# A change to a kernel

A Trainium2 kernel in raw Bass. Each change is traced through the code before it is run; then its result is given, and at the end why.

## The inputs

From the reference program:

~~~python
D_MODEL = 1024
BATCH = 1
SEQ = 512
DEPTH = 1
MOBA_HEADS = 8
MOBA_HEAD_DIM = 64
MOBA_BLOCK = 256
MOBA_TOPK = 3
MOBA_Q_CHUNK = 16
MOBA_WIDTH = MOBA_HEADS * MOBA_HEAD_DIM
DIFF_HEADS = 4
DIFF_HEAD_DIM = 64
DIFF_Q_BLOCK = 128
DIFF_WIDTH = DIFF_HEADS * 2 * DIFF_HEAD_DIM
N_BRANCHES = 2
IN_COLS = 3 * MOBA_WIDTH + 3 * DIFF_WIDTH + N_BRANCHES * D_MODEL
D_FF = -(-8 * D_MODEL // (3 * 256)) * 256
NORM_EPS = 1e-6
SUBLN_EPS = 1e-5
ALIBI_MAX_BIAS = 8.0
NEG = -1e30
CHUNK = 64
N_MEM = 256
MEM_HEADS = 4
MEM_HEAD_DIM = D_MODEL // MEM_HEADS
MIX_WIDTH = D_MODEL
HG_WIDTH = MIX_WIDTH // 2
HG_HEADS = 4
HG_HEAD_DIM = HG_WIDTH // HG_HEADS
SB_WIDTH = MIX_WIDTH - HG_WIDTH
SB_HEADS = 8
SB_HEAD_DIM = SB_WIDTH // SB_HEADS
SB_BLOCK = 128
D_FF_2 = 2816
IN_COLS_2 = 4 * HG_WIDTH + 3 * SB_WIDTH
EPS = 1e-6
_drawn_inputs = setup_inputs
def setup_inputs(seed=0):
    out = dict(first_inputs(seed))
    for name, value in second_inputs(seed + 1).items():
        if name != "x":
            out[name + "_2"] = value
    return out
def setup_inputs(seed=0):
    import zlib
    import numpy as np
    out = dict(_drawn_inputs(seed))
    spreads = {}
    factors = {'lam_q1': 8.0,
     'ffn1_norm_2': 8.0,
     'mix_norm_2': 4.5,
     'hg_gnorm_2': 8.0,
     'sb_gnorm_2': 46.897,
     'mem_q_norm_2': 8.0,
     'mem_kv_norm_2': 8.0,
     'ffn2_norm_2': 25.719}
    for name, (base, spread) in spreads.items():
        noise = np.random.default_rng([zlib.crc32(name.encode()), seed]).standard_normal(out[name].shape)
        drawn = base * np.exp(spread * noise) if base else spread * noise
        out[name] = __import__('jax').numpy.asarray(drawn.astype(out[name].dtype))
    for name, factor in factors.items():
        out[name] = (out[name] * factor).astype(out[name].dtype)
    return out
~~~

## The kernel

This version passes the check below. Parts that the changes do not touch are left out, as marked.

~~~python
import math
from contextlib import ExitStack
import numpy as np
import concourse.bass as bass
from concourse import mybir
F32 = mybir.dt.float32
F32R = mybir.dt.float32r
U32 = mybir.dt.uint32
ALU = mybir.AluOpType
ACT = mybir.ActivationFunctionType
AX = mybir.AxisListType
P = 128
T = 512
D = 1024
KD = D // P
# ... lines 16 to 24 stand in the diff
LEVELS = (64, 32, 16, 8, 4, 2, 1)
EXPLOG = 6
AHEAD = 3
GROUPS = ((0, 3), (3, 1), (4, 1), (5, 1), (6, 1), (7, 1))
LO = [0, 128, 384, 768]
PO = [0, 512, 896, 1152]
def slopes():
    s = (2.0 ** (-8.0 * np.arange(1, 13) / 12)).astype(np.float32)
    diff = np.arange(4) * 3 + 2
    moba = np.setdiff1d(np.arange(12), diff)
    return [float(v) for v in s[moba]], [float(v) for v in s[diff]]
class Op:
    def __init__(self, queue, fn, waits, sem):
        self.queue, self.fn, self.sem = queue, fn, sem
        self.waits = [w for w in waits if w is not None]
        self.value = None
        self.awaited = sem is not None
        for w in self.waits:
            w.awaited = True
class Queues:
    def __init__(self):
        self.q = {n: [] for n in ("pe", "act", "dve", "pool", "sp")}
    def put(self, queue, fn, waits, sem=None):
        op = Op(queue, fn, waits, sem)
        self.q[queue].append(op)
        return op
    def pe(self, fn, *waits):
        return self.put("pe", fn, waits)
    def act(self, fn, *waits):
        return self.put("act", fn, waits)
    def dve(self, fn, *waits):
        return self.put("dve", fn, waits)
    def pool(self, fn, *waits):
        return self.put("pool", fn, waits)
    def dma(self, sem, fn, *waits, queue="sp"):
        return self.put(queue, fn, waits, sem)
    def number(self):
        count = {}
        for name, ops in self.q.items():
            for op in ops:
                if op.awaited:
                    key = op.sem if op.sem is not None else name
                    count[key] = count.get(key, 0) + (16 if op.sem is not None else 1)
                    op.value = (key, count[key])
        return count
    def play(self, eng, name, sems):
        seen = {}
        for op in self.q[name]:
# ... lines 73 to 77 left out
            ins = op.fn(eng)
            if op.value is not None:
                ins.then_inc(sems[op.value[0]], 16 if op.sem is not None else 1)
class Ring:
    def __init__(self, items):
        self.free = [(i, ()) for i in items]
    def take(self):
        return self.free.pop(0)
# ... lines 86 to 91 stand in the diff
        self.plan, self.used = plan, []
        self.Q = Queues()
        self.tiles = Ring(range(NTILE))
        self.banks = Ring(range(8))
        self.n_dma = self.n_split = 0
# ... lines 97 to 101 left out
        self.buf_free = {}
        self.explog_loaded = False
    def tile(self):
        i, w = self.tiles.take()
        return i, self.m["TS"][:, i, :], w
# ... lines 107 to 109 left out
    def load(self, dst, src, *waits, queue="sp"):
        self.n_small += 1
        return self.Q.dma(f"small{self.n_small}", lambda e: e.dma_start(dst, src), *waits, queue=queue)
# ... lines 113 to 117 left out
    def weight_dma(self):
        n = self.n_dma
        name, k0, kt, c0 = self.plan[n]
        src = self.dram[name].rearrange("(c p) n -> p c n", p=P)[:, k0:k0 + kt, c0:c0 + P]
        s = n % NRAW
        dst = self.m["RAW"][:, s, 0:kt, :]
        self.raw_dma[n] = self.Q.dma(f"raw{s}", lambda e: e.dma_start(dst, src), self.raw_free[s])
# ... lines 125 to 140 left out
    def mtile(self, name, k0, kt, c0, xh, xl, bk, cols, waits):
        return self.mtiles([(name, k0, kt, c0)], xh, xl, [(bk, waits)], cols, ahead=False)[0]
    def mtiles(self, specs, xh, xl, bks, cols, order=None, ahead=True):
        n = len(self.used)
        self.used += specs
        if self.plan is None:
            return [self.Q.pe(lambda e: None) for _ in specs]
        while self.n_split < min(len(self.plan), n + NSPL):
            self.weight_split()
        WH, WL = self.m["WH"], self.m["WL"]
        kt = specs[0][2]
        parts = [self.split.pop(n + i) for i in range(len(specs))]
        last = [None] * len(specs)
        order = list(order or range(kt))
        for k in order:
            (ah, oh), (al, ol) = xh(k), xl(k)
            for i, ((hi, lo), (bk, waits)) in enumerate(zip(parts, bks)):
                s = (n + i) % NSPL
                first = [hi, oh] + (list(waits) if k == order[0] else [])
                self.Q.pe(lambda e, k=k, s=s, bk=bk, ah=ah: e.matmul(bk[:, 0:cols], WH[:, s, k, :], ah, start=k == order[0], stop=False), *first)
                self.Q.pe(lambda e, k=k, s=s, bk=bk, ah=ah: e.matmul(bk[:, 0:cols], WL[:, s, k, :], ah, start=False, stop=False), lo)
                last[i] = self.Q.pe(lambda e, k=k, s=s, bk=bk, al=al: e.matmul(bk[:, 0:cols], WH[:, s, k, :], al, start=False, stop=k == order[-1]), ol)
        for i in range(len(specs)):
            self.spl_free[(n + i) % NSPL] = last[i]
        while ahead and self.n_split < min(len(self.plan), n + len(specs) + NSPL):
            self.weight_split()
        return last
    def split_tile(self, src, h, l, *waits):
        a = self.Q.act(lambda e: e.activation(h, src, ACT.Copy), *waits)
        b = self.Q.dve(lambda e: e.tensor_tensor(l, src, h.bitcast(F32), ALU.subtract), a, *waits)
        return a, b
    def square_add(self, acc, c, x, cols, *waits):
        Q = self.Q
# ... lines 174 to 180 left out
        add = Q.dve if c == KD - 1 else Q.pool
        op = add(lambda e: e.tensor_tensor(ap[:, 0:cols], ap[:, 0:cols], sq[:, 0:cols], ALU.add), s, prev)
        self.tiles.give(j, op)
        return i, ap, op
    def rstd(self, acc, ones, eps, cols=T):
        Q = self.Q
        i, ap, op = acc
        ones_op = self.ones if ones is self.m["onesD"] else self.const
        b, bk, bw = self.bank()
        mm = Q.pe(lambda e: e.matmul(bk[:, 0:cols], ones, ap[:, 0:cols], start=True, stop=True), op, ones_op, *bw)
# ... lines 191 to 199 left out
        p = Q.dve(lambda e: e.scalar_tensor_tensor(a[:, 0:cols], bk[:, 0:cols], eps, a[:, 0:cols], ALU.add, ALU.mult), p)
# ... lines 201 to 204 left out
    def feed(self, c, gcol, op):
        Q, m = self.Q, self.m
# ... lines 207 to 211 left out
        self.acc = self.square_add(self.acc if c else None, c, x, T, op)
        if c == KD - 1:
            self.R = None
    def norm(self):
        if self.R is None:
            self.R = self.rstd(self.acc, self.m["onesD"], 1e-6)
# ... lines 218 to 221 left out
    def constants(self):
        Q, m = self.Q, self.m
        ident = m["ident"]
        a = Q.pool(lambda e: e.memset(ident, 0.0))
        self.ident = Q.pool(lambda e: e.affine_select(out=ident, in_=ident, compare_op=ALU.not_equal, fill=1.0, base=0,
                                                      pattern=[[-1, P]], channel_multiplier=1), a)
        Q.pool(lambda e: e.memset(m["onesD"], 1.0 / D))
        Q.pool(lambda e: e.memset(m["eps"][:, 0:1], 4.0e-6))
        self.ones = Q.pool(lambda e: e.memset(m["eps"][:, 1:2], 4.0e-5))
    def more_constants(self):
        Q, m = self.Q, self.m
        blk = m["blk"]
        dm = m["Dm"]
        a = Q.pool(lambda e: e.iota(dm, [[1, T]], base=-384, channel_multiplier=-1, allow_small_or_imprecise_dtypes=True))
        self.dm = Q.pool(lambda e: e.affine_select(out=dm, in_=dm, compare_op=ALU.is_ge, fill=-1.0e33, base=384,
                                                   pattern=[[-1, T]], channel_multiplier=1), a)
        yield
        Q.pool(lambda e: e.memset(m["one128"], 1.0 / 128))
        Q.pool(lambda e: e.memset(m["negones"], -1.0))
        a = Q.pool(lambda e: e.memset(blk, 0.0))
        a = Q.pool(lambda e: e.memset(blk[0:64, 0:64], 1.0 / 64), a)
        a = Q.pool(lambda e: e.memset(blk[64:128, 64:128], 1.0 / 64), a)
        a = Q.pool(lambda e: e.memset(m["negtri"], -1.0), a)
        Q.pool(lambda e: e.affine_select(out=m["negtri"], in_=m["negtri"], compare_op=ALU.is_ge, fill=0.0, base=0,
                                         pattern=[[-1, P]], channel_multiplier=1), a)
# ... lines 247 to 255 stand in the diff
        for n, H in enumerate(LEVELS):
            yield
            mk = m["masks"][:, n, :]
            nb = P // (2 * H)
            a = Q.pool(lambda e, mk=mk: e.memset(mk, 1.0))
            for pattern, base, mult in (([[-2 * H, nb], [0, 2 * H]], 0, 1), ([[2 * H, nb], [0, 2 * H]], H - 1, -1),
                                        ([[0, nb], [1, 2 * H]], -H, 0)):
                v = mk.rearrange("p (m h) -> p m h", h=2 * H)
                a = Q.pool(lambda e, v=v, pattern=pattern, base=base, mult=mult: e.affine_select(
                    out=v, in_=v, compare_op=ALU.is_ge, fill=0.0, base=base, pattern=pattern, channel_multiplier=mult), a)
        for i in range(2):
            a = Q.pool(lambda e, i=i: e.memset(m["AT"][:, i, :], 0.0))
        self.const = a
    GAINS = (("norm_mix_pre_g", 8), ("norm_mix_post_g", 8), ("norm_ffn_pre_g", 8), ("norm_ffn_post_g", 8),
             ("ffn1_norm_2", 8), ("mix_norm_2", 8), ("mem_q_norm_2", 8), ("mem_kv_norm_2", 8), ("ffn2_norm_2", 8),
             ("final_norm_2", 8), ("diff_subln_g", 1), ("hg_gnorm_2", 4), ("sb_gnorm_2", 4))
    def first_gain(self):
        Q, m = self.Q, self.m
        i, t, w = self.tile()
        ld = self.load(t[0:KD, 0:P], self.dram["norm_mix_pre_g"].rearrange("l (c p) -> (l c) p", p=P), *w)
        b, bk, bw = self.bank()
        tr = Q.pe(lambda e: e.transpose(bk[:, 0:KD], t[0:KD, 0:P], m["ident"][0:KD, 0:KD]), self.ident, ld, *bw)
# ... lines 278 to 280 left out
    def small_loads(self):
        i, t, w = self.tile()
        row, loads, self.col = 0, [], {}
        for name, n in self.GAINS:
            self.col[name] = row
            if row:
                v = self.dram[name]
                src = v.rearrange("(c p) -> c p", p=P) if len(v.shape) == 1 else v.rearrange("l (c p) -> (l c) p", p=P)
                loads.append(self.load(t[row - KD:row - KD + n, 0:P], src, *w))
            row += n
        self.col["lb"] = row
        loads.append(self.load(t[row - KD:row, 0:P], self.dram["hg_lb_raw_2"].rearrange("l (c p) -> (l c) p", p=P), *w))
        self.lam = t[:, P:P + 256].rearrange("p (k f) -> p k f", k=4)
        self.lam_loads = [self.load(self.lam[:, k, :], self.dram[nm][0, :].partition_broadcast(P), *w)
                          for k, nm in enumerate(("lam_q1", "lam_k1", "lam_q2", "lam_k2"))]
        self.small_rows = (i, t, row, loads)
    def small_inputs(self):
        Q, m, G = self.Q, self.m, self.m["G"]
        i, t, row, loads = self.small_rows
        b, bk, bw = self.bank()
        tr = Q.pe(lambda e: e.transpose(bk[:, 0:row], t[0:row, 0:P], m["ident"][0:row, 0:row]), self.ident, *loads, *bw)
        self.gains = Q.dve(lambda e: e.tensor_copy(G[:, KD:KD + row], bk[:, 0:row]), tr)
        self.banks.give(b, self.gains)
    def small_terms(self):
        Q, m, G = self.Q, self.m, self.m["G"]
# ... lines 306 to 310 left out
        S = m["SM"]
        a = Q.dve(lambda e: e.tensor_tensor(S[:, 0:4], G[:, r:r + 4], G[:, r + 4:r + 8], ALU.max), a)
        a = Q.dve(lambda e: e.tensor_tensor(S[:, 4:8], G[:, r:r + 4], S[:, 0:4], ALU.subtract), a)
        a = Q.dve(lambda e: e.tensor_tensor(S[:, 8:12], G[:, r + 4:r + 8], S[:, 0:4], ALU.subtract), a)
        self.explog()
        a = Q.act(lambda e: e.activation(S[:, 4:12], S[:, 4:12], ACT.Exp), a)
        a = Q.dve(lambda e: e.tensor_tensor(S[:, 0:4], S[:, 4:8], S[:, 8:12], ALU.add), a)
        a = Q.dve(lambda e: e.reciprocal(S[:, 12:16], S[:, 0:4]), a)
        a = Q.dve(lambda e: e.tensor_tensor(S[:, 16:20], S[:, 4:8], S[:, 12:16], ALU.mult), a)
        a = Q.dve(lambda e: e.tensor_scalar(S[:, 20:24], S[:, 16:20], -1.0, 1.0, ALU.mult, ALU.add), a)
        a = Q.dve(lambda e: e.tensor_tensor(lam[:, 0, :], lam[:, 0, :], lam[:, 1, :], ALU.mult), a, *lw)
        a = Q.dve(lambda e: e.tensor_tensor(lam[:, 2, :], lam[:, 2, :], lam[:, 3, :], ALU.mult), a)
        a = Q.dve(lambda e: e.reduce_sum(S[:, 24:25], lam[:, 0, :], axis=AX.X), a)
        a = Q.dve(lambda e: e.reduce_sum(S[:, 25:26], lam[:, 2, :], axis=AX.X), a)
        self.tiles.give(self.small_rows[0], a)
        self.explog()
        a = Q.act(lambda e: e.activation(S[:, 26:28], S[:, 24:26], ACT.Exp), a)
        a = Q.dve(lambda e: e.tensor_tensor(S[:, 28:29], S[:, 27:28], S[:, 26:27], ALU.subtract), a)
        self.small = Q.dve(lambda e: e.tensor_scalar(S[:, 29:30], S[:, 28:29], -lam_init, None, ALU.add), a)
    def load_x(self):
# ... lines 331 to 333 left out
        for c in range(0, KD, 2):
# ... lines 335 to 338 left out
            lt.append((i, v, self.load(v, xd[:, :, c * P:(c + 2) * P], *w, *w2)))
            if self.plan is not None:
# ... lines 341 to 343 left out
        Q, m = self.Q, self.m
# ... lines 345 to 363 left out
    def load_mem(self):
        Q, m = self.Q, self.m
        md = self.dram["mem_2"].rearrange("b (i p) d -> p (b i) d", p=P)
        g0 = self.col["mem_kv_norm_2"]
        self.mh, self.ml, acc = [], [], None
        def load(c):
            i, t, w = self.tile()
            v = t.rearrange("p (i f) -> p i f", i=2)
            return i, v, self.load(v, md[:, :, c * P:(c + 2) * P], *w)
        ahead = load(0)
        yield
        for c in range(0, KD, 2):
            i, v, ld = ahead
            if c + 2 < KD:
                ahead = load(c + 2)
            b, bk, bw = self.bank()
            for a in range(2):
                for j in range(2):
                    tr = Q.pe(lambda e, a=a, j=j, bk=bk, v=v: e.transpose(
                        bk[:, (2 * a + j) * P:(2 * a + j + 1) * P], v[:, j, a * P:(a + 1) * P], m["ident"]), ld, self.ident, *bw)
            self.tiles.give(i, tr)
            parts = []
            for a in range(2):
                n = c + a
                x, g = bk[:, a * 256:(a + 1) * 256], m["G"][:, g0 + n:g0 + n + 1]
                h, l = m["MH"][:, n, :], m["ML"][:, n, :]
                oh = Q.act(lambda e, x=x, g=g, h=h: e.activation(h, x, ACT.Copy, scale=g), tr, self.gains)
                self.mh.append((h, oh))
                parts.append((x, g, h, l))
                acc = self.square_add(acc, n, x, 256, tr)
            read = Q.q["act"][-1]
            for x, g, h, l in parts:
                ol = Q.dve(lambda e, x=x, g=g, h=h, l=l: e.scalar_tensor_tensor(l, x, g, h.bitcast(F32), ALU.mult, ALU.subtract), read)
                self.ml.append((l, ol))
            self.banks.give(b, ol)
            yield
        j, r, o = self.rstd(acc, m["onesD"], 1e-6, 256)
        self.RM = Q.dve(lambda e: e.tensor_copy(m["RM"], r[:, 0:256]), o)
        self.tiles.give(j, self.RM)
    def proj(self, name, c0, h, l, cols, evac):
        b, bk, bw = self.bank()
        mm = self.mtile(name, 0, len(h), c0, lambda k: h[k], lambda k: l[k], bk, cols, bw)
# ... lines 406 to 410 left out
    def hgroup(self, projections):
        bks = [self.bank() for _ in projections]
        mms = self.mtiles([(name, 0, KD, c0) for name, c0, _ in projections], lambda k: self.h[k], lambda k: self.l[k],
                          [(bk, bw) for _, bk, bw in bks], T, ahead=len(bks) > 1)
        done = []
        for (b, bk, _), mm, (_, _, evac) in zip(bks, mms, projections):
            done.append(evac(bk, mm))
            self.banks.give(b, done[-1][2])
        return done
# ... lines 420 to 435 left out
    def turn(self, src, n):
        Q = self.Q
        i, t, op = src
        b, bk, bw = self.bank()
        for j in range(n):
            tr = Q.pe(lambda e, j=j: e.transpose(bk[:, j * P:(j + 1) * P], t[:, j * P:(j + 1) * P], self.m["ident"]), op, self.ident, *bw)
# ... lines 442 to 446 left out
    def scores(self, q, k, half, slope, L, st):
        Q, m = self.Q, self.m
        r = slice(64 * half, 64 * half + 64)
        bi, B, bw = self.tile()
        bias = Q.pool(lambda e: e.tensor_scalar(B, m["Dm"], slope, None, ALU.mult), self.dm, *bw)
        for i in range(4):
# ... lines 453 to 456 left out
            last = Q.dve(lambda e, i=i, n=n, bk=bk: e.tensor_tensor_reduce(
                out=L[:, LO[i]:LO[i] + n], in0=bk[:, 0:n], in1=B[:, 384 - i * P:T], scale=1.0, scalar=-3.0e38,
                op0=ALU.add, op1=ALU.max, accum_out=st[:, i:i + 1]), mm, bias, *self.buf_free.get(id(L), ()))
            self.banks.give(b, last)
        self.tiles.give(bi, last)
        return last, mm
    def exps(self, L, st, op):
        Q = self.Q
        neg = Q.dve(lambda e: e.tensor_scalar(st[:, 4:8], st[:, 0:4], -1.0, None, ALU.mult), op)
        for i in range(4):
            v = L[:, LO[i]:LO[i] + P * (i + 1)]
            self.explog()
            ex = Q.act(lambda e, i=i, v=v: e.activation(v, v, ACT.Exp, bias=st[:, 4 + i:5 + i], accum_out=st[:, 8 + i:9 + i]), neg)
        return Q.dve(lambda e: e.reciprocal(st[:, 12:16], st[:, 8:12]), ex)
    def turn_probs(self, L, PT, op):
        Q = self.Q
        before = self.buf_free.get(id(PT), ())
        ops = []
        for j in range(4):
            b, bk, w = self.bank()
            n = P * (4 - j)
            for i in range(j, 4):
                v = L[:, LO[i] + j * P:LO[i] + (j + 1) * P]
                tr = Q.pe(lambda e, i=i, j=j, v=v, bk=bk: e.transpose(bk[:, (i - j) * P:(i - j + 1) * P], v, self.m["ident"]), op, self.ident, *w)
            dst = PT[:, PO[j]:PO[j] + n]
            if j % 2:
                cp = Q.dve(lambda e, dst=dst, bk=bk, n=n: e.tensor_copy(dst, bk[:, 0:n]), tr, *before)
            else:
                cp = Q.act(lambda e, dst=dst, bk=bk, n=n: e.activation(dst, bk[:, 0:n], ACT.Copy), tr, *before)
            self.banks.give(b, cp)
            ops.append(cp)
        self.buf_free[id(L)] = (tr,)
        return ops
    def values(self, v, cols, PT, ops, bk, rows, bw):
        Q = self.Q
        for j in range(4):
            n = P * (4 - j)
            mm = Q.pe(lambda e, j=j, n=n: e.matmul(bk[rows, j * P:T], v[1].rearrange("p (j f) -> p j f", f=P)[:, j, cols],
                                                   PT[:, PO[j]:PO[j] + n], start=j == 0, stop=j == 3), v[2], ops[j], *bw)
        self.buf_free[id(PT)] = (mm,)
        return mm
    def softmax_unit(self, u, qkv):
        Q, m = self.Q, self.m
        q, k, vt = qkv
        diff = u >= 4
# ... lines 502 to 509 stand in the diff
        e0 = self.exps(L[0], st[0], o0)
        o1, mm = self.scores(q, k, 1, sl[1], L[1], st[1])
        self.tiles.give(q[0], mm)
        self.tiles.give(k[0], mm)
        n0 = self.scaled(L[0], st[0], e0)
        yield
        gh, gl = m["GH"][:, u, :], m["GL"][:, u, :]
        if diff:
            e1 = self.exps(L[1], st[1], o1)
            e1 = Q.dve(lambda e: e.tensor_scalar(st[1][:, 12:16], st[1][:, 12:16], m["SM"][:, 29:30], None, ALU.mult), e1, self.small)
# ... lines 520 to 529 stand in the diff
            self.tiles.give(v[0], mm)
            acc = self.square_add(None, 0, bk, T, mm)
            yield
            y = self.head_norm(acc, bk, mm, m["one128"], 1e-5, m["G"][:, 120:121])
            self.banks.give(b, y[2])
            a, l = self.split_tile(y[1], gh, gl, y[2])
            self.tiles.give(y[0], l)
        else:
# ... lines 538 to 546 stand in the diff
            a, l = self.split_tile(bk, gh, gl, mm)
            self.banks.give(b, l)
        self.gh[u], self.gl[u] = (gh, a), (gl, l)
    def scaled(self, L, st, op):
        for i in range(4):
            w = L[:, LO[i]:LO[i] + P * (i + 1)]
            o = self.Q.dve(lambda e, i=i, w=w: e.tensor_scalar(w, w, st[:, 12 + i:13 + i], None, ALU.mult), op)
        return o
    def head_norm(self, acc, bk, mm, ones, eps, gain):
        Q = self.Q
        R = self.rstd(acc, ones, eps)
        i, t, w = self.tile()
# ... lines 559 to 565 stand in the diff
                if next(g, running) is running:
                    running.remove(g)
        for projections, stages in units:
            done = []
            for p in projections:
                step()
                done += p() or ()
            running.append(stages(done))
# ... lines 574 to 579 stand in the diff
        Q, m = self.Q, self.m
        GH, GL = m["GH"], m["GL"]
        xh, xl = (lambda k: self.h[k]), (lambda k: self.l[k])
        for n, (f0, nf) in enumerate(THIRDS):
            for f in range(nf):
# ... lines 585 to 587 left out
                specs = [(gate, 0, KD, g0 + c), (up, 0, KD, u0 + c)]
                if n == f == 0:
                    mg, mu = self.mtiles(specs, xh, xl, [(bkg, wg), (bku, wu)], T)
                else:
                    mg, = self.mtiles(specs[0:1], xh, xl, [(bkg, wg)], T)
# ... lines 593 to 596 left out
                if not n == f == 0:
                    mu, = self.mtiles(specs[1:2], xh, xl, [(bku, wu)], T)
# ... lines 599 to 602 left out
                self.gh[f], self.gl[f] = (GH[:, f, :], a), (GL[:, f, :], d)
            if n == 2:
                self.end_norm()
            for mt in range(KD):
                b, bk, bw = self.bank()
                mm = self.mtile(down, f0, nf, mt * P, lambda k: self.gh[k], lambda k: self.gl[k], bk, T, bw)
                self.banks.give(b, evac(n, mt, bk, mm))
            self.gfree = mm
    def first_block(self):
        Q, m, col = self.Q, self.m, self.col
        HH, HL = m["HH"], m["HL"]
        self.gh, self.gl, self.gfree = [None] * 8, [None] * 8, None
# ... lines 615 to 633 stand in the diff
        def split_merged():
            c = len(mh)
            i, t, o = merged[c]
            a, d = self.split_tile(t, HH[:, c, :], HL[:, c, :], o, self.hfree)
            self.tiles.give(i, d)
            mh.append((HH[:, c, :], a))
            ml.append((HL[:, c, :], d))
        for mt in range(KD):
            if mt + AHEAD < KD:
                gate(0, mt + AHEAD)
                gate(1, mt + AHEAD)
                if mt + AHEAD == KD - 1:
                    self.end_norm()
            t2 = []
# ... lines 648 to 654 stand in the diff
            (i0, s0, o0), (i1, s1, o1) = t2
            add = Q.dve if mt == KD - 1 else Q.pool
            o = add(lambda e, s0=s0, s1=s1: e.tensor_tensor(s0, s0, s1, ALU.add), o0, o1)
            self.tiles.give(i1, o)
            merged.append((i0, s0, o))
            if mt + AHEAD >= KD:
                while len(mh) < mt:
# ... lines 662 to 665 left out
        for first, n in GROUPS:
            bks = [self.bank() for _ in range(n)]
            mms = self.mtiles([("w_out", 0, KD, (first + i) * P) for i in range(n)], lambda k: mh[k], lambda k: ml[k],
                              [(bk, bw) for _, bk, bw in bks], T)
            for i, ((b, bk, _), mm) in enumerate(zip(bks, mms)):
                outs.append(self.plain(T)(bk, mm))
                self.banks.give(b, outs[-1][2])
                acc = self.square_add(acc, first + i, outs[-1][1], T, outs[-1][2])
# ... lines 674 to 677 left out
        def evac(third, mt, bk, mm):
            if third == 0:
                i, t, w = self.tile()
                o = Q.dve(lambda e: e.tensor_copy(t, bk), mm, *w)
                outs.append((i, t, o))
            else:
                i, t, p = outs[mt]
                o = Q.dve(lambda e: e.tensor_tensor(t, bk, t, ALU.add), mm, p)
                outs[mt] = (i, t, o)
                if third == 2:
                    state[0] = self.square_add(state[0], mt, t, T, o)
# ... lines 689 to 691 left out
    def post_norm(self, outs, acc, gcol, nextcol, heads):
        Q, m = self.Q, self.m
# ... lines 694 to 696 left out
        R = self.rstd(acc, m["onesD"], 1e-6)
        for c, (i, t, o) in enumerate(outs):
            x, ox = self.x[c]
            a = Q.dve(lambda e, t=t, c=c: e.scalar_tensor_tensor(t, t, G[:, gcol + c:gcol + c + 1], R[1], ALU.mult, ALU.mult), R[2], o)
            add = Q.pool if c % 2 else Q.dve
            b = add(lambda e, x=x, t=t: e.tensor_tensor(x, x, t, ALU.add), a, ox)
# ... lines 703 to 706 left out
            if c in (1, 3, 5):
                made.append(self.memory_mtile(cols[len(made)]))
# ... lines 709 to 711 left out
    def add_x(self, scale, nextcol):
        Q = self.Q
        def evac(mt, bk, mm, last=True):
            x, ox = self.x[mt]
            o = Q.dve(lambda e: e.scalar_tensor_tensor(x, bk, scale, x, ALU.mult, ALU.add), mm, ox)
            self.x[mt] = (x, o)
            if last and nextcol is not None:
                self.feed(mt, nextcol, o)
            elif last:
                self.acc = self.square_add(self.acc if mt else None, mt, x, T, o)
                self.turn_out(mt, o)
            return o
        return evac
    def half_ffn(self, gu, down, nextcol):
        evac = self.add_x(0.5, nextcol)
        self.ffn(gu, 0, gu, FF, down, lambda third, mt, bk, mm: evac(mt, bk, mm, third == 2))
    def stick_map(self, q, k, half, N):
        Q, m = self.Q, self.m
        r = slice(64 * half, 64 * half + 64)
        bks, ns = [], []
        for j in range(4):
            n = P * (4 - j)
            b, bk, w = self.bank()
            mm = Q.pe(lambda e, j=j, n=n, bk=bk: e.matmul(bk[:, 0:n], k[1][r, j * P:(j + 1) * P], q[1][r, j * P:T], start=True, stop=True),
                      q[2], k[2], *w)
            bks.append((b, bk))
            v = N[:, PO[j]:PO[j] + n]
            a = Q.act(lambda e, v=v, bk=bk, n=n: e.activation(v, bk[:, 0:n], ACT.Abs), mm, *self.buf_free.get(id(N), ()))
            self.explog()
            a = Q.act(lambda e, v=v: e.activation(v, v, ACT.Exp, scale=-1.0), a)
            self.explog()
            a = Q.act(lambda e, v=v: e.activation(v, v, ACT.Ln, bias=1.0), a)
            a = Q.dve(lambda e, v=v, bk=bk, n=n: e.scalar_tensor_tensor(v, bk[:, 0:n], 0.0, v, ALU.max, ALU.add), a)
# ... lines 745 to 767 stand in the diff
        Q, m = self.Q, self.m
        q, k, vt = qkv
# ... lines 770 to 789 stand in the diff
        self.banks.give(b, y[2])
        gh, gl = m["GH"][:, 4 + u, :], m["GL"][:, 4 + u, :]
        a, l = self.split_tile(y[1], gh, gl, y[2], self.gfree)
        self.tiles.give(y[0], l)
        self.gh[4 + u], self.gl[4 + u] = (gh, a), (gl, l)
    def gated_unit(self, u, qfig):
        Q, m = self.Q, self.m
        q, f, vt = qfig[0:3]
        S = m["SM"]
        oml, lb = S[:, 20 + u:21 + u], S[:, 16 + u:17 + u]
        a = Q.dve(lambda e: e.tensor_scalar(f[1], f[1], oml, lb, ALU.mult, ALU.add), f[2], self.small)
# ... lines 801 to 803 left out
        kk = Q.dve(lambda e: e.tensor_scalar(f[1], f[1], -1.0, 1.0, ALU.mult, ALU.add), ln)
        bi, B, w = self.tile()
        bo = Q.dve(lambda e: e.tensor_tensor_scan(B, m["reset"], lf, 0.0, ALU.mult, ALU.add), ln, self.const, *w)
# ... lines 807 to 809 left out
        At = m["AT"][:, u % 2, :]
        A3 = At.rearrange("p (i t) -> p i t", t=P)
        def prepare(H):
            ei, E, w = self.tile()
            B4, E4, k4, q4 = (x.rearrange("p (m h) -> p m h", h=2 * H) for x in (B, E, f[1], q[1]))
            edge = B4[:, :, H - 1:H].to_broadcast([P, T // (2 * H), H])
# ... lines 816 to 818 left out
            ex = Q.act(lambda e: e.activation(E, E, ACT.Exp), a)
            Q.dve(lambda e: e.tensor_tensor(E4[:, :, 0:H], E4[:, :, 0:H], k4[:, :, 0:H], ALU.mult), ex, kk)
            a = Q.dve(lambda e: e.tensor_tensor(E4[:, :, H:2 * H], E4[:, :, H:2 * H], q4[:, :, H:2 * H], ALU.mult), ex, q[2])
            return ei, E, a
        def level(n, prep, cp):
            ei, E, a = prep
            b, bk, bw = self.bank()
            for i in range(4):
                s = slice(i * P, (i + 1) * P)
                mm = Q.pe(lambda e, s=s: e.matmul(bk[:, s], E[:, s], E[:, s], start=True, stop=True), a, *bw)
            self.tiles.give(ei, mm)
            mk = m["masks"][:, n, :].bitcast(U32).unsqueeze(1).to_broadcast([P, 4, P])
            cp = Q.dve(lambda e: e.copy_predicated(A3, mk, bk.rearrange("p (i t) -> p i t", t=P)), mm, cp, self.const,
                       *self.buf_free.get(("AT", u % 2), ()))
            self.banks.give(b, cp)
# ... lines 834 to 839 stand in the diff
        prep += [prepare(LEVELS[3])]
        yield
        cp = level(2, prep[2], cp)
        prep += [prepare(LEVELS[4])]
        cp = level(3, prep[3], cp)
        prep += [prepare(LEVELS[5])]
        yield
# ... lines 847 to 855 left out
        yield
        cp = level(6, prep[6], cp)
        b, bk, bw = self.bank()
        for i in range(4):
            s = slice(i * P, (i + 1) * P)
            mm = Q.pe(lambda e, s=s, bk=bk: e.matmul(bk[:, s], f[1][:, s], q[1][:, s], start=True, stop=True), kk, q[2], *bw)
        dg = m["ident"].bitcast(U32).unsqueeze(1).to_broadcast([P, 4, P])
# ... lines 863 to 867 left out
        et = Q.act(lambda e: e.activation(tot, B3[:, :, P - 1], ACT.Exp), bo, *self.buf_free.get(("tot", u % 2), ()))
# ... lines 869 to 873 left out
        yield
        b, bk, bw = self.bank()
        for i in range(3):
            s = slice(i * P, (i + 1) * P)
# ... lines 878 to 881 left out
        for i in (1, 2):
            st.append(Q.dve(lambda e, i=i, bk=bk: e.scalar_tensor_tensor(
                St[:, i * P:(i + 1) * P], St[:, (i - 1) * P:i * P], tot[:, i:i + 1], bk[:, i * P:(i + 1) * P], ALU.mult, ALU.add), st[-1], et))
        self.banks.give(b, st[-1])
        self.buf_free[("tot", u % 2)] = (st[-1],)
        yield
        b, bk, bw = self.bank()
        for i in range(4):
            s = slice(i * P, (i + 1) * P)
# ... lines 891 to 893 left out
        self.buf_free[("AT", u % 2)] = (mm,)
# ... lines 895 to 897 left out
        acc = self.square_add(None, 0, bk, T, mm)
        yield
        c = self.col["hg_gnorm_2"] + u
        y = self.head_norm(acc, bk, mm, m["one128"], 1e-6, m["G"][:, c:c + 1])
# ... lines 902 to 905 left out
        gh, gl = m["GH"][:, u, :], m["GL"][:, u, :]
        a, l = self.split_tile(y[1], gh, gl, o, self.gfree)
        self.tiles.give(y[0], l)
        self.gh[u], self.gl[u] = (gh, a), (gl, l)
    def memory_unit(self, u, done):
        Q, m = self.Q, self.m
        q, (ki, kv, ko) = done[0:2], self.mem_k[u]
        L, PT, st = m["L"][u % 2], m["PT"][u % 2], m["ST"][:, u % 2, :]
        for p in range(2):
# ... lines 915 to 923 left out
            for a in range(2):
                i = 2 * p + a
                self.explog()
                ex = Q.act(lambda e, i=i, a=a, bk=bk: e.activation(L[:, i * 256:(i + 1) * 256], bk[:, a * 256:(a + 1) * 256], ACT.Exp,
# ... lines 928 to 937 left out
        for j in range(2):
# ... lines 939 to 941 left out
            cp = Q.act(lambda e, j=j, bk=bk: e.activation(PT[:, j * T:(j + 1) * T], bk, ACT.Copy), tr, *self.buf_free.get(id(PT), ()))
            self.banks.give(b, cp)
            pts.append(cp)
        self.buf_free[id(L)] = (tr,)
        yield
        v = self.mem_v[u]
        for d in range(2):
            b, bk, w = self.bank()
            for j in range(2):
                mm = Q.pe(lambda e, j=j, d=d, bk=bk: e.matmul(bk, v[1][:, (2 * d + j) * P:(2 * d + j + 1) * P], PT[:, j * T:(j + 1) * T],
                                                              start=j == 0, stop=j == 1), v[2], pts[j], *w)
            n = 2 * u + d
            gh, gl = m["GH"][:, n, :], m["GL"][:, n, :]
            a, l = self.split_tile(bk, gh, gl, mm, self.gfree)
            self.banks.give(b, l)
            self.gh[n], self.gl[n] = (gh, a), (gl, l)
        self.tiles.give(v[0], mm)
        self.buf_free[id(PT)] = (mm,)
    def memory_mtile(self, c0):
        b, bk, bw = self.bank()
        mm, = self.mtiles([("mem_w_kv_2", 0, KD, c0)], lambda k: self.mh[k], lambda k: self.ml[k], [(bk, bw)], 256)
        return b, bk, mm
    def memory_pair(self, made):
        Q, m = self.Q, self.m
        i, t, w = self.tile()
        for d, (b, bk, mm) in enumerate(made):
# ... lines 968 to 970 left out
    def out_proj(self, name, nextcol, order):
        evac = self.add_x(1.0, nextcol)
        for first, n in GROUPS:
            mts = range(first, first + n)
            bks = [self.bank() for _ in mts]
            mms = self.mtiles([(name, 0, KD, mt * P) for mt in mts], lambda k: self.gh[k], lambda k: self.gl[k],
                              [(bk, bw) for _, bk, bw in bks], T, order)
            for mt, (b, bk, _), mm in zip(mts, bks, mms):
                self.banks.give(b, evac(mt, bk, mm))
        self.gfree = mm
    def second_block(self):
        Q, m = self.Q, self.m
# ... lines 983 to 987 left out
        def gated(u):
            c = u * P
            return ([lambda: [self.hproj("w_in_2", c, self.normed())],
                     lambda: [self.hproj("w_in_2", 512 + c, self.normed(1.0, ACT.Sigmoid))],
                     lambda: [self.hproj("w_in_2", 1024 + c, self.normed())]],
                    lambda done: self.gated_unit(u, done))
        def stick(u):
            c = u * P
            return ([lambda: out_gate(u),
# ... lines 997 to 999 left out
                    lambda done: self.stick_unit(u, done))
        self.mem_v = [None] * 4
        made = {}
        def half(u, d):
            made[u, d] = self.memory_mtile(D + u * 256 + d * P)
            if d:
                self.mem_v[u] = self.memory_pair([made[u, 0], made[u, 1]])
        def turned(u):
            self.mem_v[u] = self.turn(self.mem_v[u], 4)
        self.pipeline([f(u) for u in range(4) for f in (gated, stick)], [lambda u=u, d=d: half(u, d) for u in range(3) for d in range(2)])
        self.end_norm()
        self.out_proj("w_out_2", col["mem_q_norm_2"], range(KD))
        units = []
        for u in range(4):
# ... lines 1014 to 1022 stand in the diff
        self.finish()
    def turn_out(self, c, op):
        Q, m = self.Q, self.m
        if c == 0:
            self.gained, self.outs = [], []
        else:
            self.outs.append(self.turn(self.gained[-1], 4))
# ... lines 1030 to 1032 left out
        self.gained.append((i, t, o))
    def finish(self):
        Q, m = self.Q, self.m
        self.outs.append(self.turn(self.gained[-1], 4))
        i, ap, op = self.acc
        b, bk, bw = self.bank()
        for j in range(4):
            mm = Q.pe(lambda e, j=j: e.matmul(bk[:, j:j + 1], ap[:, j * P:(j + 1) * P], m["onesD"][:, 0:1], start=True, stop=True), op, *bw)
# ... lines 1041 to 1045 left out
        p = Q.dve(lambda e: e.scalar_tensor_tensor(a, bk[:, 0:4], 1e-6, a, ALU.add, ALU.mult), p)
        o = Q.dve(lambda e: e.scalar_tensor_tensor(r, a, 3.0, r, ALU.subtract, ALU.mult, reverse0=True), p)
        od = self.out.rearrange("b (i p) d -> p (b i) d", p=P)
        for c, (i, y, oy) in enumerate(self.outs):
# ... lines 1050 to 1057 left out
    def more_small(self):
# ... lines 1059 to 1062 left out
    def emit(self):
# ... lines 1064 to 1069 left out
        next(self.consts)
# ... lines 1071 to 1073 left out
def program(nc, dram, out):
    with ExitStack() as ctx:
        def sb(name, shape, dt=F32):
            return ctx.enter_context(nc.sbuf_tensor(name, shape, dt))
        mem = {}
        mem["RAW"] = sb("RAW", [P, NRAW, KD, P])
        mem["WH"] = sb("WH", [P, NSPL, KD, P], F32R)
        mem["WL"] = sb("WL", [P, NSPL, KD, P], F32R)
        for n in ("HH", "HL", "GH", "GL"):
            mem[n] = sb(n, [P, KD, T], F32R)
        for n in ("MH", "ML"):
            mem[n] = sb(n, [P, KD, 256], F32R)
        mem["RM"] = sb("RM", [P, 256])[:, :]
        mem["X"] = sb("X", [P, KD, T])
        mem["TS"] = sb("TS", [P, NTILE, T])
# ... lines 1089 to 1095 stand in the diff
            mem[n] = sb(n, [P, T])[:, :]
        mem["G"] = sb("G", [P, 128])
        mem["eps"] = sb("eps", [P, 2])
        mem["SM"] = sb("SM", [P, 32])
        mem["ST"] = sb("ST", [P, 2, 16])
        mem["PS"] = [ctx.enter_context(nc.psum_tensor(f"ps{i}", [P, T], F32))[:, :] for i in range(8)]
        plan = Program(dram, out, mem, None)
        plan.emit()
        prog = Program(dram, out, mem, plan.used)
# ... lines 1105 to 1130 left out
def kernel(**inputs):
# ... lines 1132 to 1137 left out
    for name in _INS:
        a = _np.ascontiguousarray(inputs[name])
        arrays[f"in_{name}"] = a
        ap = nc.dram_tensor(f"in_{name}", a.shape, _mybir.dt.from_np(a.dtype), kind="ExternalInput").ap()
        if len(a.shape) == 3 and name not in ("x", "mem_2"):
            ap = ap.rearrange("l k n -> (l k) n")
        dram[name] = ap
    out = nc.dram_tensor("out_0", (1, T, D), _mybir.dt.float32, kind="ExternalOutput").ap()
# ... lines 1146 to 1148 left out
~~~

## The check

Each version is built for the chip and then run in the instruction-level simulator with its race detector on. The run must end, and the outputs must be finite and agree with the reference within bounds. A version can fail by a data race, a semaphore race, a deadlock, NaN or inf, wrong values, a read of memory that it has not written, or a refusal by the build. The simulator fills memory that was never written with NaN and refuses most reads of bytes that still belong to an earlier tile.

## Change 1, to the kernel above

~~~diff
--- before.py
+++ after.py
@@ -16,9 +16,7 @@
 FF = 2816
 KF = FF // P
 THIRDS = ((0, 8), (8, 8), (16, 6))
-NEG = -1.0e30
-NEARLY = 6
-MEM_AT = (1, 1, 2, 2, 3, 3, 4, 4, 5, 5)
+MEM_AT = ((2, 0), (2, 1), (2, 2), (3, 1), (3, 2), (4, 1))
 NRAW = 4
 NSPL = 3
 NTILE = 17
@@ -86,6 +84,12 @@
     def give(self, item, *last):
         assert all(i != item for i, _ in self.free)
         self.free.append((item, last))
+def also(projections, n, fn):
+    p = projections[n]
+    def both():
+        fn()
+        return p()
+    projections[n] = both
 class Program:
     def __init__(self, dram, out, mem, plan):
         self.dram, self.out, self.m = dram, out, mem
@@ -247,9 +251,6 @@
         a = Q.pool(lambda e: e.memset(m["strict"], 1.0))
         Q.pool(lambda e: e.affine_select(out=m["strict"], in_=m["strict"], compare_op=ALU.is_ge, fill=0.0, base=-1,
                                          pattern=[[1, P]], channel_multiplier=-1), a)
-        a = Q.pool(lambda e: e.memset(m["negmask"], 0.0))
-        Q.pool(lambda e: e.affine_select(out=m["negmask"], in_=m["negmask"], compare_op=ALU.is_ge, fill=NEG, base=-1,
-                                         pattern=[[1, P]], channel_multiplier=-1), a)
         yield
         a = Q.pool(lambda e: e.memset(m["reset"], 1.0))
         Q.pool(lambda e: e.memset(m["reset"].rearrange("p (i t) -> p i t", t=P)[:, :, 0:1], 0.0), a)
@@ -502,8 +503,6 @@
         sl = [DIFF_S[u - 4]] * 2 if diff else MOBA_S[2 * u:2 * u + 2]
         L, PT = m["L"], m["PT"]
         st = [m["ST"][:, 0, :], m["ST"][:, 1, :]]
-        if u == 0:
-            yield
         o0, mm = self.scores(q, k, 0, sl[0], L[0], st[0])
         v = self.turn(vt, 4)
         yield
@@ -520,10 +519,11 @@
             for i in range(4):
                 w0, w1 = (x[:, LO[i]:LO[i] + P * (i + 1)] for x in L)
                 c = st[1][:, 12 + i:13 + i]
-                n1 = Q.dve(lambda e, w1=w1, w0=w0, c=c: e.scalar_tensor_tensor(w0, w1, c, w0, ALU.mult, ALU.add), e1, n0)
-            self.buf_free[id(L[1])] = (n1,)
+                n1 = Q.dve(lambda e, w1=w1, w0=w0, c=c: e.scalar_tensor_tensor(w1, w1, c, w0, ALU.mult, ALU.add), e1, n0)
+            self.buf_free[id(L[0])] = (n1,)
             yield
-            pt = self.turn_probs(L[0], PT[0], n1)
+            yield
+            pt = self.turn_probs(L[1], PT[0], n1)
             yield
             b, bk, bw = self.bank()
             mm = self.values(v, slice(0, P), PT[0], pt, bk, slice(0, P), bw)
@@ -538,9 +538,10 @@
             pt0 = self.turn_probs(L[0], PT[0], n0)
             n1 = self.scaled(L[1], st[1], self.exps(L[1], st[1], o1))
             yield
-            pt1 = self.turn_probs(L[1], PT[1], n1)
             b, bk, bw = self.bank()
             self.values(v, slice(0, 64), PT[0], pt0, bk, slice(0, 64), bw)
+            yield
+            pt1 = self.turn_probs(L[1], PT[1], n1)
             yield
             mm = self.values(v, slice(64, P), PT[1], pt1, bk, slice(64, P), bw)
             self.tiles.give(v[0], mm)
@@ -559,7 +560,7 @@
         o = Q.dve(lambda e: e.scalar_tensor_tensor(t, bk, gain, R[1], ALU.mult, ALU.mult), R[2], mm, self.small, *w)
         self.tiles.give(R[0], o)
         return i, t, o
-    def pipeline(self, units, tail=()):
+    def pipeline(self, units, tail=(), last=None):
         running = []
         def step():
             for g in list(running):
@@ -574,6 +575,9 @@
         for p in tail:
             step()
             p()
+        if last is not None:
+            step()
+            last()
         while running:
             step()
     def ffn(self, gate, g0, up, u0, down, evac):
@@ -615,19 +619,23 @@
         def unit(u):
             base = 128 * u if u < 4 else 1536 + 128 * (u - 4)
             ps = [("w_in", base, self.normed(0.125)), ("w_in", base + 512, self.normed()), ("w_in", base + 1024, self.normed())]
-            return ([lambda: self.hgroup(ps)] if u == 0 else [lambda p=p: self.hgroup([p]) for p in ps], lambda done: self.softmax_unit(u, done))
+            if u:
+                return [lambda p=p: self.hgroup([p]) for p in ps], lambda done: self.softmax_unit(u, done)
+            return [lambda: self.hgroup(ps), early.pop(0)], lambda done: self.softmax_unit(u, done)
         gates = {}
         def gate(br, mt):
             if (br, mt) not in gates:
                 gates[br, mt] = self.hproj("w_in", 3072 + br * D + mt * P, self.normed(1.0, ACT.Sigmoid))
             return gates[br, mt]
-        early = [lambda br=br, mt=mt: gate(br, mt) for mt in range(3) for br in range(2)]
+        def early_gate(br, mt):
+            gate(br, mt)
+        early = [lambda br=br, mt=mt: early_gate(br, mt) for mt in range(3) for br in range(2)]
         units = [unit(u) for u in (0, 4, 5, 6, 7, 1, 2, 3)]
-        units[1][0].append(self.more_small)
-        for n, at in enumerate(MEM_AT):
-            units[at][0].append(lambda: next(mem, None))
-        mem = self.mem_steps = self.load_mem()
-        self.pipeline(units, early[0:NEARLY])
+        mem = self.load_mem()
+        also(units[1][0], 2, self.more_small)
+        for u, p in MEM_AT:
+            also(units[u][0], p, lambda: next(mem, None))
+        self.pipeline(units, early)
         for _ in mem:
             pass
         merged, mh, ml = [], [], []
@@ -648,7 +656,7 @@
             for br, w in enumerate(("w_branch_a", "w_branch_b")):
                 si, s, so = gate(br, mt)
                 b, bk, bw = self.bank()
-                mm = self.mtile(w, 0, 4, mt * P, lambda k: self.gh[4 * br + k], lambda k: self.gl[4 * br + k], bk, T, bw)
+                mm, = self.mtiles([(w, 0, 4, mt * P)], lambda k: self.gh[4 * br + k], lambda k: self.gl[4 * br + k], [(bk, bw)], T)
                 o = Q.dve(lambda e, s=s, bk=bk: e.tensor_tensor(s, bk, s, ALU.mult), mm, so)
                 self.banks.give(b, o)
                 t2.append((si, s, o))
@@ -745,23 +753,33 @@
             a = Q.dve(lambda e, v=v: e.tensor_tensor(v[:, 0:P], v[:, 0:P], m["strict"], ALU.mult), a, self.const)
             ns.append(a)
         return bks, ns, mm
-    def stick_weights(self, L, N, bks, ns):
-        Q, m = self.Q, self.m
+    def later_sums(self, N, ns):
+        Q = self.Q
+        i, S, w = self.tile()
+        def at(j, t, n=1):
+            return N[:, PO[j] + (t - j) * P:PO[j] + (t - j + n) * P]
+        a = Q.dve(lambda e: e.tensor_tensor(S[:, 0:P], at(2, 3), at(3, 3), ALU.add), ns[2], ns[3], *w)
+        Q.dve(lambda e: e.tensor_tensor(S[:, P:2 * P], at(1, 2), at(2, 2), ALU.add), ns[1], ns[2], *w)
+        c = Q.dve(lambda e: e.tensor_tensor(S[:, 2 * P:3 * P], at(1, 3), S[:, 0:P], ALU.add), ns[1], a, *w)
+        return [[(1, at(1, 1), ns[1]), (2, S[:, P:3 * P], c)], [(2, at(2, 2), ns[2]), (3, S[:, 0:P], a)], [(3, at(3, 3), ns[3])], []], i
+    def stick_weights(self, L, N, bks, ns, later):
+        Q, m = self.Q, self.m
+        sums, i = later
         ops = []
         for j, (b, bk) in enumerate(bks):
             n = P * (4 - j)
-            Q.pe(lambda e, j=j, n=n, bk=bk: e.matmul(bk[:, 0:n], m["negtri"], N[:, PO[j]:PO[j] + n], start=False, stop=False,
-                                                     skip_group_check=True), ns[j], self.const)
-            for i in range(j + 1, 4):
-                Q.pe(lambda e, i=i, j=j, bk=bk: e.matmul(bk[:, (i - j) * P:(4 - j) * P], m["negones"], N[:, PO[i]:PO[i] + P * (4 - i)],
-                                                         start=False, stop=False, skip_group_check=True), ns[i])
-            mm = Q.pe(lambda e, bk=bk: e.matmul(bk[:, 0:P], m["ident"], m["negmask"], start=False, stop=True, skip_group_check=True),
-                      self.ident, self.const, ns[j])
+            mm = Q.pe(lambda e, j=j, n=n, bk=bk: e.matmul(bk[:, 0:n], m["negtri"], N[:, PO[j]:PO[j] + n], start=False, stop=j == 3,
+                                                          skip_group_check=True), ns[j], self.const)
+            for t, src, op in sums[j]:
+                c = slice((t - j) * P, (t - j) * P + src.shape[1])
+                mm = Q.pe(lambda e, c=c, bk=bk, src=src: e.matmul(bk[:, c], m["negones"], src, start=False, stop=True, skip_group_check=True), op)
             v = L[:, PO[j]:PO[j] + n]
             self.explog()
             ex = Q.act(lambda e, v=v, bk=bk, n=n: e.activation(v, bk[:, 0:n], ACT.Exp), mm, ns[j], *self.buf_free.get(id(L), ()))
             self.banks.give(b, ex)
-            ops.append(ex)
+            ops.append(Q.pool(lambda e, v=v: e.affine_select(out=v[:, 0:P], in_=v[:, 0:P], compare_op=ALU.is_ge, fill=0.0, base=-1,
+                                                             pattern=[[1, P]], channel_multiplier=-1), ex))
+        self.tiles.give(i, mm)
         self.buf_free[id(N)] = (mm,)
         return ops
     def stick_unit(self, u, qkv):
@@ -770,20 +788,23 @@
         L, N = m["L"], m["PT"]
         z0, n0, mm = self.stick_map(q, k, 0, N[0])
         v = self.turn(vt, 4)
-        yield
-        w0 = self.stick_weights(L[0], N[0], z0, n0)
+        later = self.later_sums(N[0], n0)
+        yield
+        w0 = self.stick_weights(L[0], N[0], z0, n0, later)
         yield
         z1, n1, mm = self.stick_map(q, k, 1, N[1])
         self.tiles.give(q[0], mm)
         self.tiles.give(k[0], mm)
         b, bk, bw = self.bank()
         self.values(v, slice(0, 64), L[0], w0, bk, slice(0, 64), bw)
-        yield
-        w1 = self.stick_weights(L[1], N[1], z1, n1)
+        later = self.later_sums(N[1], n1)
+        yield
+        w1 = self.stick_weights(L[1], N[1], z1, n1, later)
         yield
         mm = self.values(v, slice(64, P), L[1], w1, bk, slice(64, P), bw)
         self.tiles.give(v[0], mm)
         acc = self.square_add(None, 0, bk, T, mm)
+        yield
         yield
         c = self.col["sb_gnorm_2"] + u
         y = self.head_norm(acc, bk, mm, m["blk"], 1e-6, m["G"][:, c:c + 1])
@@ -834,6 +855,7 @@
             return cp
         prep = [prepare(LEVELS[0]), prepare(LEVELS[1])]
         yield
+        yield
         cp = level(0, prep[0], None)
         prep += [prepare(LEVELS[2])]
         cp = level(1, prep[1], cp)
@@ -1014,9 +1036,9 @@
             ps = [lambda c=c: [self.hproj("mem_w_q_2", c, self.normed(0.0625))] for c in (u * 256, u * 256 + P)]
             units.append((ps, lambda done, u=u: self.memory_unit(u, done)))
         for u in range(3):
-            units[u][0].append(lambda u=u: turned(u))
-        units[3][0].append(lambda: half(3, 0))
-        self.pipeline(units, [lambda: half(3, 1), lambda: turned(3)])
+            also(units[u][0], 1, lambda u=u: turned(u))
+        also(units[3][0], 0, lambda: half(3, 0))
+        self.pipeline(units, [lambda: half(3, 1)], lambda: turned(3))
         self.end_norm()
         self.out_proj("mem_w_o_2", col["ffn2_norm_2"], range(KD))
         self.half_ffn("ffn2_w_gu_2", "ffn2_w_down_2", None)
@@ -1089,7 +1111,7 @@
         for n in ("L", "PT"):
             mem[n] = [sb(f"{n}{i}", [P, 1280])[:, :] for i in range(2)]
         mem["AT"] = sb("AT", [P, 2, T])
-        for n in ("ident", "onesD", "one128", "negones", "blk", "negtri", "strict", "negmask"):
+        for n in ("ident", "onesD", "one128", "negones", "blk", "negtri", "strict"):
             mem[n] = sb(n, [P, P])[:, :]
         mem["masks"] = sb("masks", [P, len(LEVELS), P])
         for n in ("Dm", "reset"):
~~~

### Trace

1. Hunks in order.
- Constants: `NEG` and `NEARLY` go; `MEM_AT` becomes six (unit, projection) pairs.
- `also` wraps a projection so that a helper runs before it.
- `negmask` goes: its constants, its matmul and its buffer.
- `softmax_unit`: the unit-0 `yield` goes. The diff combination writes L[1] instead of L[0] and gains a `yield`; moba's `turn_probs(L[1])` moves one stage later.
- `pipeline` gains `last`.
- `first_block`: one gate moves into unit 0, helpers no longer count as steps, and `mtile` becomes `mtiles`.
- `later_sums` pre-adds blocks of N into one TS tile; `stick_weights` uses it and masks L on Pool.
- `stick_unit` and `gated_unit` each gain a `yield`; the memory units use `also`.

2. Diff L buffers. Does the next unit overwrite L[1] before its transposes are recorded? Each unit after unit 0 has three steps. Unit A runs scores-0, then scores-1, then n1 in steps 1 to 3. In step 4 A is empty and B runs `scores(... L[0])`, which waits on `self.buf_free[id(L[0])] = (n1,)`. In step 5 A, first in `running`, emits `turn_probs(L[1], PT[0], n1)`, which sets `buf_free[id(L)] = (tr,)`; only then does B write L[1]. That order closes it. PT[0] is read by A in step 6 and rewritten by B in step 8, after `buf_free[id(PT)] = (mm,)`.

3. n1 in place: `out=w1, in0=w1, in1=w0` is elementwise over identical ranges, and it waits e1 and n0. Three of the four n1 operations carry no wait of their own, but DVE is FIFO and the last one is the one awaited.

4. Moba: seg3 is pt0, seg4 values 0, seg5 `turn_probs(L[1])`, seg6 values 1. After unit 0, unit 4 writes L[0] at step 4 (pt0 was emitted at step 3) and L[1] at step 5, after unit 0's seg5. The output bank is held for three stages, with at most a few others beside it out of eight.

5. `also`, `early` and mem. `p` is captured before replacement, so there is no recursion. `early.pop(0)` runs when `units` is built, after `early` exists; `early_gate` returns None, so `done` keeps q, k and v. `load_mem` has five yields; six nexts run load(0), then c = 0, 2, 4, 6, then the rstd part. `more_small` sits at units[1] projection 2, before the first next at (2,0) and before unit 4's use of `self.small` in units[2]. Its body is left out. Whether another left-out line reads `self.mem_steps` is not visible.

6. `mtiles` with look-ahead. Can the early weight splits deadlock? Each wait names an Op already emitted and every queue plays in emission order, so no cycle can form; `self.spl_free[(n + i) % NSPL]` is set before the extra splits.

7. `later_sums` arithmetic, PO = 0, 512, 896, 1152. Column block t of bank j needs the sum of N_i[t] for i = j+1..t.
- j=0: t=1 gets at(1,1). t=2 gets S[P:2P] = N1[2]+N2[2], and t=3 gets S[2P:3P] = N1[3]+N2[3]+N3[3]; one 256-column source covers both.
- j=1: t=2 gets at(2,2), and t=3 gets S[0:P].
- j=2: t=3 gets at(3,3). j=3 gets nothing.
The sums equal those of the old loop. All operands are F32 in SBUF.

8. Waits on S and N. The S[P:2P] add has no listener, but `c` follows it on DVE and PE waits on `c`; `c` itself waits on `a`. ScalarE, VectorE and GpSimd queues are strict FIFO by the Trainium skill's PSUM page. `self.tiles.give(i, mm)` uses the j=3 matmul, which follows every reader of S; the skill states that matmuls complete in program order. `buf_free[id(N)] = (mm,)` names PE only, yet DVE's reads of N precede `c`, which PE awaited before that mm.

9. PSUM. Map matmuls start each bank, and later ones accumulate with `start=False` after `ns[j]`, hence after the ACT and DVE reads of that bank. Columns 0:P of banks 0 to 2 never see a later `stop=True`. Is that a fault? `last_mm` has no effect on hardware, and `skip_group_check=True` stands on these lines.

10. Masking. Pool's `affine_select` waits `ex`, touches SBUF only, keeps t - s - 1 >= 0 as `negmask` did, and `values` waits on `ops[j]`, now the Pool op. Before the select, though, masked entries hold exp(z): N is zeroed by `strict` there, so the `negtri` sum is 0 and z is unreduced. Can exp overflow past z of about 88? `mix_norm_2` is raised 4.5 times, which scales z by about 20, and weight spreads are not visible. An inf would be replaced by 0 in the select rather than multiplied, so outputs stay finite, but an intermediate inf is conceivable. This stays open.

11. Stick and gated slots. Stick maps hold four banks plus the output bank at seg3: five. With `half` holding one in the tail that is six, and the delayed gated output bank at step 4 makes seven, before `stick_weights` releases four. Under eight. Stick A ends at step 7, before stick B starts at step 8, given four stick projections. Tiles: one extra S per map and one overlapping accumulator. A rough count comes near the 17 tiles, though left-out lines prevent an exact one.

12. Memory units. `turned(u)` runs before projection 1, so before that unit's stages. For unit 3, `half(3,1)` then a step then `turned(3)` is the old order. L[u%2] returns after four steps, and an older unit steps before a newer one.

13. Weighing. The order and the sums close. The riskiest new access is Pool's in-place select on L, closed by its wait on `ex` and by `values` waiting on `ops[j]`. What remains is overflow of exp on masked entries, then tile exhaustion at the build. A pass is the likelier forecast.

Verdict before the run: it passes the check (chance of passing: 68 in 100).

### Result

The version produced NaN or inf.

~~~text
NonfiniteError: dt.float32@ps0_set:[[512, 128], [1, 256]]_acted has 1 nonfinite elements, 0.0030517578125%
~~~

## Trying a fix

Step 10 left this fault open. `ps0_set` with `[512, 128], [1, 256]`, marked `_acted`, fits `stick_weights` at j=2, where n=256; one of 32768 elements is 0.0030517578125%. The later Pool select cannot prevent it: the exponent must be bounded before `ACT.Exp`.

~~~diff
--- before.py
+++ after.py
@@ -776,6 +776,7 @@
             v = L[:, PO[j]:PO[j] + n]
             self.explog()
-            ex = Q.act(lambda e, v=v, bk=bk, n=n: e.activation(v, bk[:, 0:n], ACT.Exp), mm, ns[j], *self.buf_free.get(id(L), ()))
-            self.banks.give(b, ex)
+            low = Q.dve(lambda e, v=v, bk=bk, n=n: e.tensor_scalar(v, bk[:, 0:n], -1.0, 0.0, ALU.mult, ALU.max), mm, ns[j], *self.buf_free.get(id(L), ()))
+            ex = Q.act(lambda e, v=v: e.activation(v, v, ACT.Exp, scale=-1.0), low)
+            self.banks.give(b, low)
             ops.append(Q.pool(lambda e, v=v: e.affine_select(out=v[:, 0:P], in_=v[:, 0:P], compare_op=ALU.is_ge, fill=0.0, base=-1,
                                                              pattern=[[1, P]], channel_multiplier=-1), ex))
~~~

Kept entries are z minus softplus(z) minus later sums, so at most 0 apart from rounding; the bound leaves them alone and caps masked ones at exp(0)=1 before Pool clears them. VectorE now reads the bank and writes L after the old waits, ScalarE waits on it, and the bank returns after its last reader. No buffer is added. The remaining risk is a second fault, such as wrong values elsewhere, hidden by the early stop. Chance of passing: 87 in 100.

The patched version passed the check.

The run confirms that bounding the argument ahead of `ACT.Exp` removes the non-finite value, and the check found no second fault; the patched version was not run on a chip. It cures the fault and keeps the Pool select and `later_sums`, and leaves `negmask` out. It gives up ScalarE's direct read of the bank: each block gains a VectorE operation that Exp awaits. "Leaves them alone" holds only up to rounding, since a kept entry slightly above 0 is clipped.

## Why change 1 failed

The check fails a version for "NaN or inf" separately from "wrong values", and the run shows that this covers an intermediate that a later operation erases. Before the change the `negmask` matmul added -1e30 to the masked scores in PSUM, so Exp never received them bare.

On a chip (not run) `affine_select` with `fill=0.0` would replace the inf before `values`, which waits on that op, so by the code only the checker objects.

The trace in hindsight. Step 10 reached the place and then left it open. It asked about 88 and rightly called an intermediate inf conceivable, but did not set that against the check, for which "so outputs stay finite" is not enough.

It rightly found that z is scaled by about 20, but left the size of z unestimated because "weight spreads are not visible". The printed `'mix_norm_2': 4.5` enters both q and k, a factor of 20.25. If baseline scores spread by about 1 (an assumption), a spread near 20 has a tail near 88 at about 4.4 deviations, and each of 8 stick heads forms 4 diagonal blocks with 8256 masked entries each, 264192 in all. Under that assumption and a roughly normal spread, an overflow among so many bare scores was likely.

Step 13 rightly put overflow of exp first among what remained, yet without bounding it called a pass the likelier forecast, and the verdict gave 68 in 100. The tile exhaustion feared there did not show: the build ran, and the patched version, which keeps the same `later_sums` tile, passed.

To carry over. When a mask moves from before an exponential to after it, show from the inputs that the argument at the masked positions stays below overflow, or clamp it in the code before the exponential. A later select hides an inf from the output but not from a check on intermediates.
